# A change to a kernel

A Trainium2 kernel in raw Bass. Each change is traced through the code before it is run; then its result is given, and at the end why.

## The inputs

From the reference program:

~~~python
D_MODEL = 1024
BATCH = 1
SEQ = 256
DEPTH = 1
D_MIX = D_MODEL
RWKV_WIDTH = D_MIX // 2
RWKV_HEAD_DIM = 64
RWKV_HEADS = RWKV_WIDTH // RWKV_HEAD_DIM
DECAY_LORA = 64
ICLR_LORA = 64
GATE_LORA = 128
GLA_V_WIDTH = D_MIX - RWKV_WIDTH
GLA_HEADS = 4
GLA_DV = GLA_V_WIDTH // GLA_HEADS
GLA_DK = GLA_DV // 2
GLA_K_WIDTH = GLA_HEADS * GLA_DK
GLA_GATE_LORA = 16
GLA_TAU = 16.0
GLA_CHUNK = 16
N_GROUPS = 4
EXPERTS_PER_GROUP = 8
N_EXPERTS = N_GROUPS * EXPERTS_PER_GROUP
TOP_K = 2
D_EXPERT = 512
MOE_BLOCK = 128
RMS_EPS = 1e-6
RWKV_GN_EPS = 64e-5
RWKV_SPLITS = (RWKV_WIDTH, RWKV_WIDTH, RWKV_WIDTH, DECAY_LORA, DECAY_LORA, ICLR_LORA, ICLR_LORA, GATE_LORA)
GLA_SPLITS = (GLA_K_WIDTH, GLA_K_WIDTH, GLA_V_WIDTH, GLA_GATE_LORA, GLA_GATE_LORA, GLA_V_WIDTH)
RWKV_COLS = sum(RWKV_SPLITS)
D_IN_PROJ = RWKV_COLS + sum(GLA_SPLITS)
DEPTH_2 = 2
N_EVEN = (DEPTH_2 + 1) // 2
N_ODD = DEPTH_2 // 2
Q_BLOCK = 128
EPS = 1e-6
SB_HEADS = 8
SB_HEAD_DIM = 64
MLA_HEADS = 8
def setup_inputs(seed=0):
    out = dict(first_inputs(seed))
    for name, value in second_inputs(seed + 1).items():
        if name != "x":
            out[name + "_2"] = value
    return out
def setup_inputs(seed=0):
    import zlib
    import numpy as np
    out = dict(_drawn_inputs(seed))
    spreads = {}
    factors = {'rw_ln_b': 4.122,
     'moe_b_coarse': 3.5,
     'moe_b_fine': 3.016,
     'att_q_latent_norm_2': 5.425,
     'att_kv_latent_norm_2': 3.754,
     'att_q_norm_2': 3.385,
     'att_k_norm_2': 4.162,
     'ssm_norm_2': 42.958,
     'ssm_a_re_2': 200.0,
     'dffn_norm_2': 5.68,
     'moe_norm_2': 4.348,
     'ssm_a_im_2': 2.9,
     'ssm_log_dt_2': 2.913,
     'ssm_b_re_2': 2.863,
     'ssm_b_im_2': 3.255,
     'ssm_c_re_2': 2.995,
     'ssm_c_im_2': 2.827}
    for name, (base, spread) in spreads.items():
        noise = np.random.default_rng([zlib.crc32(name.encode()), seed]).standard_normal(out[name].shape)
        drawn = base * np.exp(spread * noise) if base else spread * noise
        out[name] = jnp.asarray(drawn.astype(out[name].dtype))
    for name, factor in factors.items():
        out[name] = (out[name] * factor).astype(out[name].dtype)
    return out
~~~

## The kernel

This version passes the check below. Parts that the changes do not touch are left out, as marked.

~~~python
from contextlib import ExitStack
import numpy as np
import concourse.bass as bass
from concourse import mybir
F32 = mybir.dt.float32
ALU = mybir.AluOpType
ACT = mybir.ActivationFunctionType
AXX = mybir.AxisListType.X
P = 128
T = 256
TT = T // P
D = 1024
KT = D // P
CH = 64
NCH = T // CH
HD = 64
NH = 8
# ... lines 18 to 22 left out
W = NH * HD
# ... lines 24 to 35 left out
N_E1, F1 = 32, 512
N_E2, F2 = 8, 3584
FC = 512
NFC = F2 // FC
CAP = P
HALF = CAP // 2
QUART = CAP // 4
THIRDS = 3 * QUART
ROOM = (CAP, THIRDS, THIRDS) + (HALF,) * 5
WIDE = sum(w > HALF for w in ROOM)
UNITS = N_E2 * NFC
PAR = {}
_n = 0
for _name, _c in (("ln1", 8), ("mu", 15), ("w0", 8), ("a0", 8), ("k_k", 4), ("k_a", 4), ("r_k", 4), ("gb", 4),
                  ("ln2", 8), ("att", 8), ("qlat", 2), ("kvlat", 1), ("dffn", 8), ("ssm", 8), ("moe", 8),
# ... lines 51 to 61 left out
def constants():
# ... lines 63 to 81 left out
    k["iota"] = np.tile(np.arange(CAP), (P, 1))
# ... lines 83 to 103 left out
        self.at, n = {}, 0
# ... lines 105 to 129 left out
def block_kernel(nc, a, out):
    ctx = ExitStack()
    with ctx:
        def sb(name, shape, dt=F32, stack=None):
            return (stack or ctx).enter_context(nc.sbuf_tensor(name, shape, dt))
# ... lines 135 to 141 left out
        hT = sb("hT", [P, KT, T])
        st = sb("st", [P, 96])
        wr = sb("wr", [P, KT, 48])
        slot = [sb(f"slot{i}", [P, KT, FC]) for i in range(3)]
# ... lines 146 to 163 left out
        gla = ExitStack()
        qkT = sb("qkT", [P, 4, T], stack=gla)
        Vg = sb("Vg", [P, TT, W], stack=gla)
        glT = sb("glT", [32, T], stack=gla)
        gw2 = sb("gw2", [32, DIRS, T], stack=gla)
        ogs = sb("ogs", [P, TT, W], stack=gla)
# ... lines 170 to 182 left out
        Yg = sb("Yg", [P, TT, W], stack=gla)
        Yq = sb("Yq", [P, TT, W], stack=gla)
        gla.close()
        rw = ExitStack()
        LN = sb("LN", [P, TT, NH, 2, CH], stack=rw)
        MQ = sb("MQ", [P, TT, NH, 2, CH], stack=rw)
        TAM = sb("TAM", [P, TT, NH, P], stack=rw)
        AR = sb("AR", [P, 4, TT, 2, P], stack=rw)
        BK = sb("BK", [P, 2, 4, T], stack=rw)
        BKh = sb("BKh", [P, 2, 4, T], stack=rw)
        Rf = sb("Rf", [P, TT, 4, P], stack=rw)
# ... lines 194 to 206 stand in the diff
        omka = sb("omka", [P, 4], stack=rw)
        mus = sb("mus", [P, 2, 15], stack=rw)
        bon = sb("bon", [P, TT, NH], stack=rw)
        headk = sb("headk", [P, 4, 2], stack=rw)
        Pc = sb("Pc", [P, DIRS, 4 * NCH], stack=rw)
        Yr = xn[:, :, 0:W]
        flat1 = slot[1][:].rearrange("p a b -> p (a b)")
        AM = flat1[:, 0:2048].rearrange("p (t h c) -> p t h c", t=TT, h=NH)
        BKt = flat1[:, 2048:4096].rearrange("p (t i w) -> p t i w", t=TT, i=2)
        X, XT, WM = [sca[:, i, :].rearrange("p (t h c) -> p t h c", t=TT, h=NH) for i in range(3)]
        flat0, flat2, flath = [x[:].rearrange("p a b -> p (a b)") for x in (slot[0], slot[2], hT)]
# ... lines 218 to 220 left out
        scad = ([sca[:, i, :] for i in range(3)], [flath[:, 0:1024], flath[:, 1024:2048], flat2[:, 2048:3072]])
        gate_ = pT[:, 4:8, :].rearrange("p a b -> p (a b)").rearrange("p (t w) -> p t w", t=TT)
        gain_ = pT[:, 8:12, :].rearrange("p a b -> p (a b)").rearrange("p (t w) -> p t w", t=TT)
        more_ = kk[:, :, :].rearrange("p a b -> p (a b)").rearrange("p (t w) -> p t w", t=TT)
        kkn = Rf[:, :, :, :].rearrange("p a b c -> p (a b c)")
        rw.close()
        slot += [sb(f"slot{i}", [P, KT, FC]) for i in range(3, 6)]
        att = ExitStack()
        sqkT = sb("sqkT", [P, 8, T], stack=att)
        sV = sb("sV", [P, TT, W], stack=att)
# ... lines 231 to 242 left out
        flat_q = wq_up[:, :, :].rearrange("p a b -> p (a b)")
        pair_of = lambda x: x.rearrange("p (h c) -> p h c", h=2)
        sp_, la = pair_of(flat_q[:, 0:6 * P]), pair_of(flat_q[:, 6 * P:12 * P])
        lf = pair_of(wkv_up[:, 0:6 * P])
        wT = pair_of(kh[:, :, :, :].rearrange("p t h c -> p (t h c)")[:, 0:6 * P])
        mz, mp = pair_of(xn[:, 0, 0:6 * P]), pair_of(xn[:, 1, 0:6 * P])
        pTt = pair_of(lat[:, :, :].rearrange("p a b -> p (a b)")[:, 0:6 * P])
        att.close()
        ssm = ExitStack()
        spare = sb("dense_part", [P, 10, T], stack=ssm)
        uT = sb("uT", [P, 4, STEP, NSTEP], stack=ssm)
        par16 = sb("par16", [P, 24, 16], stack=ssm)
        rot = sb("rot", [P, 2, 16, NSTEP], stack=ssm)
        bL = sb("bL", [P, STEP, 4, 2, P], stack=ssm)
        cL = sb("cL", [P, 16, 2, STEP + 1, 32], stack=ssm)
        lagged = sb("lagged", [P, 4, STEP, P], stack=ssm)
        yT = hT[:, 0:4, :]
        fours = xn[:, :, :].rearrange("p s (j t) -> p (s j) t", j=2)
        halves_of = lambda x, j: x.rearrange("p (j t) -> p j t", j=j)
        bN = flat3(uT).rearrange("p (j k i) -> p j k i", j=16, k=2)
        cT = flat3(rot)[:, 0:1024].rearrange("p (j k i) -> p j k i", j=16, k=2)
        lamF = flat3(lagged)[:, 0:3 * 512].rearrange("p (m t) -> p m t", m=3)
        dec4 = con[:, C0["levf"][0]:C0["levf"][0] + 16 * NSTEP].rearrange("p (j c) -> p j c", j=16)
        spare_ = spare[:, :, :].rearrange("p (m a) b -> p m (a b)", a=2)
        by_part = lambda x: x.rearrange("p (k q c) -> p k q c", k=2, q=4)
        vcos, vsin, vin, hcos = [by_part(fours[:, i, :]) for i in range(4)]
        scanned, hsin = by_part(spare_[:, 0, :]), by_part(spare_[:, 1, :])
        latest = [by_part(spare_[:, 2 + i, :]) for i in range(2)] + \
            [by_part(hT[:, 4 + 2 * i:6 + 2 * i, :].rearrange("p a b -> p (a b)")) for i in range(2)]
        gsig = xn[:, 1, 512:1024]
        gsig2 = spare[:, 0:2, :].rearrange("p a b -> p (a b)")
        ssm.close()
        ffn = ExitStack()
        sg = sb("sg", [P, 2, T], stack=ffn)
        hact = sb("hact", [P, 2, 4, T], stack=ffn)
        lg = sb("lg", [P, TT, 36], stack=ffn)
        lm = sb("lm", [P, TT, 32], stack=ffn)
        top = sb("top", [P, TT, 8], stack=ffn)
        wexp = sb("wexp", [P, TT, N_E1], stack=ffn)
        msk = sb("msk", [P, TT, N_E1], stack=ffn)
        rank = sb("rank", [P, TT, N_E1], stack=ffn)
        cnt = sb("cnt", [P, 3], stack=ffn)
        over = sb("over", [P, 1], mybir.dt.int32, stack=ffn)
        sel = sb("sel", [P, 2, TT, CAP], stack=ffn)
        selT = sb("selT", [CAP, T], stack=ffn)
        xgT = sb("xgT", [P, 2, KT, CAP], stack=ffn)
        sgx = sb("sgx", [CAP, FC], stack=ffn)
        hsb = sb("hsb", [CAP, FC], stack=ffn)
        hTs = sb("hTs", [P, 4, CAP], stack=ffn)
        yacc = sb("yacc", [CAP, D], stack=ffn)
        packed8 = ExitStack()
        xgh = sb("xgh", [P, 2, KT, HALF], stack=packed8)
        selh = sb("selh", [P, 2, TT, CAP], stack=packed8)
        selTh = sb("selTh", [CAP, T], stack=packed8)
        yacch = sb("yacch", [CAP, FC], stack=packed8)
        hTh = hTs[:, :, :].rearrange("p a b -> p (a b)")[:, 0:4 * HALF].rearrange("p (a b) -> p a b", a=4)
        rank_o = sb("rank_o", [P, TT, N_E2], stack=packed8)
        wexp_o = sb("wexp_o", [P, TT, N_E2], stack=packed8)
        cnt8 = sb("cnt8", [P, 4, N_E2], stack=packed8)
        hot = sb("hot", [P, 2, N_E2, N_E2], stack=packed8)
        lineup = sb("lineup", [P, N_E2], mybir.dt.int32, stack=packed8)
        packed8.close()
        yq = sb("yq", [P, D], stack=ffn)
        selTq = sb("selTq", [P, T], stack=ffn)
        hTq = sb("hTq", [P, 4, QUART], stack=ffn)
        hTl = sb("hTl", [P, 4, QUART], stack=ffn)
        slot += [sb(f"slot{i}", [P, KT, FC], stack=ffn) for i in (6, 7)]
        hact_ = hact[:, :, :, :].rearrange("p a b c -> p (a b c)")
        gq, uq = hact_[0:QUART, 0:FC], hact_[0:QUART, FC:2 * FC]
        part = hact_[0:2 * QUART, 2 * FC:4 * FC].rearrange("p (a b) -> p a b", a=2)
        hq = sg[:, :, :].rearrange("p a b -> p (a b)")[0:QUART, :]
        ffn.close()
        first_in = sem("first_in")
        tables_in = sem("tables_in")
        rows_in = sem("rows_in")
        x_in = sem("x_in")
# ... lines 319 to 323 left out
        v_filled, v_emptied = sem("v_filled"), sem("v_emptied")
        s_filled, s_emptied = sem("s_filled"), sem("s_emptied")
# ... lines 326 to 348 left out
        rw_folded = sem("rw_folded")
        tile_mixed = sem("tile_mixed")
        wout_filled, wout_emptied = sem("wout_filled"), sem("wout_emptied")
        pool_own = sem("pool_own")
# ... lines 353 to 390 left out
        V = Ring(psum[0:4], v_filled, v_emptied, [
            ("ln1", 4), ("gl_z", 2)]
            + [(f"gl{d}_{n}", 2) for d in range(DIRS) for n in ("q", "h")] + [(f"gl{d}_{n}", 2) for n in ("own", "y") for d in range(DIRS)]
            + [("kk", 2)]
            + [(f"rw{d}_{n}", c) for d in range(DIRS) for n, c in (("l", 8), ("inv", len(inv_at)), ("g", 2), ("r", 2), ("o", 2), ("s", 2), ("y", 2))]
            + [("mixT", 2), ("ln2", 2), ("route1", 1), ("ln2b", 2), ("route1b", 1), ("rank1", 1),
               ("att", 4), ("lat", 2), ("q_up", 4), ("kv_up", 4), ("wout2", 3),
               ("dffn", 2), ("wout2b", 1), ("dffnb", 2), ("ffn", 4 * NFC), ("ssm", 4), ("u", 4), ("s5y", 4), ("glu", 3),
# ... lines 399 to 403 left out
        S_ = Ring(psum[4:8], s_filled, s_emptied, [
# ... lines 405 to 409 left out
            + [("ffn", 4 * NFC), ("lag", 4), ("s5in", 16), ("glu", 4)])
# ... lines 411 to 451 left out
        for n, i in (("g2", 2), ("g0", 0), ("g1", 1), ("r3", 2), ("g3", 0), ("r1", 1), ("r0", 0), ("r2", 1),
# ... lines 453 to 471 left out
        moe2 = Experts("moe2", N_E2, NFC, moe2_use, S_.at["glu"] + 3)
        class Mixed:
            def __init__(self):
# ... lines 475 to 481 left out
                half = [(k, c) for k in range(WIDE, N_E2) for c in range(NFC)]
                self.seq, due = [], 0
                for n in range(UNITS):
                    k, c = (wide if wide and n == due else half).pop(0)
                    if k < WIDE:
                        due = n + (4 if ROOM[k] == CAP and c < NFC - 1 else 2)
                    self.seq.append((k, c))
                self.at = {u: n for n, u in enumerate(self.seq)}
                self.chosen = sorted(range(N_E2), key=self.first)
# ... lines 491 to 513 left out
            def turns(self, n):
                return [k for k in range(N_E2) if self.at[k, 2] == n]
            def scatters(self, n):
                return [k for k in range(N_E2) if self.at[k, NFC - 1] + 2 == n]
# ... lines 518 to 579 left out
        def arrived(eng, name):
            i, n = loads[name]
            eng.wait_ge(slot_in[i], 16 * n)
            return slot[i]
        win = lambda i: a["w_in_tiles"][i]
        by_tile_ = lambda *names: [f"{n}{t}" for n in names for t in range(TT)]
        ROOTS = by_tile_("ln1") + ["gla", "kk"] + by_tile_("gn", "ln2", "halves") + ["lat", "heads"] + \
            by_tile_("dffn", "ssm", "moe")
        NORMS = ["ln1", "ln2", "att", "dffn", "ssm", "moe"]
        block = ctx.enter_context(nc.Block())
        @block.sync
        def _(sp):
            def load(name, src, ring=None, item=None):
# ... lines 593 to 597 left out
                sp.dma_start(slot[i][:, 0:src.shape[1], 0:src.shape[2]], src).then_inc(slot_in[i], 16)
# ... lines 599 to 604 left out
            load("g1", win(1))
# ... lines 606 to 619 left out
            def flat_slot(i):
                return slot[i][:].rearrange("p a b -> p (a b)")
# ... lines 622 to 630 left out
            g1, u1, d1 = a["moe_w_gate"], a["moe_w_up"], a["moe_w_down"]
            def weight(e, j, src):
                i = weight_slot(e, j)
                sp.dma_start(flat_slot(i), src[e]).then_inc(slot_in[i], 16)
            sp.dma_start(wr[:, :, 0:36], a["wr1"].rearrange("(t p) n -> p t n", p=P)).then_inc(router_in, 16)
            sp.dma_start(wr[:, :, 36:44], a["moe_router_2"][0].rearrange("(t p) n -> p t n", p=P)).then_inc(router_in, 16)
            sp.wait_ge(v_filled, V.at["rw0_y"] + 2)
            weight(1, 2, d1)
            sp.wait_ge(s_filled, S_.at["rw1_h"] + 2)
            weight(0, 1, u1)
# ... lines 641 to 652 stand in the diff
                    weight(e, 0, g1)
                    sp.wait_ge(gu_read, e - 1)
                    weight(e, 1, u1)
                sp.wait_ge(down_read, e - 1)
                weight(e, 2, d1)
            load("a3", a["att_w_latent"], gu_read, N_E1)
# ... lines 659 to 667 left out
            for u in range(NFC):
# ... lines 669 to 671 left out
                elif u == 1:
                    vw, sw = None, None
                    sp.wait_ge(v_filled, V.at["wout2b"] + 1)
# ... lines 675 to 694 left out
            for n in range(UNITS + 1):
                if n < UNITS:
                    k, c = mix2.seq[n]
                    if c == 0:
                        expert_of[k] = sp.value_load(lineup[0:1, k:k + 1], min_val=0, max_val=N_E2 - 1)
# ... lines 700 to 721 left out
        def _(pe):
# ... lines 723 to 740 left out
            def project_T(o, w, c, width=P):
                for k in range(KT):
                    last = mm(o, w[:, k, c:c + width], hT[:, k, :], k == 0, k == KT - 1)
                return last
            def project(o, w, t, c, n):
                for k in range(KT):
                    last = mm(o, hT[:, k, t * P:t * P + P], w[:, k, c:c + n], k == 0, k == KT - 1)
# ... lines 748 to 768 left out
            w = arrived(pe, "g1")
# ... lines 770 to 836 left out
            def lora(d):
                lo = 64 * d
                for i, (wt, src) in enumerate(((w2, 12), (a2, 13))):
                    for j in range(2):
                        b = S_.claim(pe, S_.at[f"rw{d}_lora"] + 2 * i + j)
                        for k in range(2):
                            c = (2 * j + k) * P
                            last = mm(b[:, k * T:k * T + T], wt[lo:lo + 64, c:c + P], pT[lo:lo + 64, src, :])
# ... lines 845 to 852 left out
            for j in range(2):
                b = V.claim(pe, V.at["kk"] + j)
# ... lines 855 to 887 left out
            def values():
                pe.wait_ge(shifted, 7)
                for t in range(TT):
                    b = S_.claim(pe, S_.at["vt"] + t)
                    for k in range(4):
                        last = nc.tensor.transpose(b[:, k * P:k * P + P], pT[:, 8 + k, t * P:t * P + P], ident)
                    last.then_inc(S_.filled, 1)
            def solved(d):
# ... lines 896 to 903 left out
                for l in range(2, NLEV + 1):
# ... lines 905 to 919 left out
                    if l == NLEV - 1:
# ... lines 921 to 923 left out
                        for t in range(TT):
                            b = S_.claim(pe, S_.at[f"rw{d}_v"] + t)
                            for h in range(NH):
                                for r in half:
                                    last = mm(b[r, h * 64:h * 64 + 64], MQ[r, t, h, 0, :], Vt[r, t, h * 64:h * 64 + 64])
# ... lines 929 to 947 left out
                for c, r in enumerate(half):
                    b = S_.claim(pe, S_.at[f"rw{d}_h"] + c)
                    for t in range(TT):
                        for h in range(NH):
                            q, hc = t * 256 + (h // 2) * 64, slice(h * 64, h * 64 + 64)
                            mm(b[half[h % 2], q:q + 64], BKt[r, t, 1, hc], Vt[r, t, hc], True, False)
# ... lines 954 to 962 left out
                for t in range(TT):
                    b = V.claim(pe, V.at[f"rw{d}_o"] + t)
                    for h in range(NH):
                        hc = slice(h * 64, h * 64 + 64)
                        for r in half:
                            mm(b[r, hc], MQ[r, t, h, 1, :], Vt[r, t, hc], True, False)
                            last = mm(b[r, hc], LN[r, t, h, 1, :], TAM[r, t, h, 64:128], False, True)
                    last.then_inc(V.filled, 1)
            def gates():
                pe.wait_ge(gate_in, 16)
                pe.wait_ge(lora_act, 2)
                for t in range(TT):
                    b = S_.claim(pe, S_.at["rw1_gate"] + t)
                    mm(b[:, :], pT[:, 14, t * P:t * P + P], g2[:, :]).then_inc(S_.filled, 1)
            def other_half():
                for j in range(2):
                    b = S_.claim(pe, S_.at["rw1_mixg"] + j)
                    for k in range(2):
                        for t in range(TT):
                            c = W + (2 * j + k) * P
# ... lines 983 to 997 left out
            def states(d, between):
# ... lines 999 to 1001 left out
                for i in range(2):
# ... lines 1003 to 1012 left out
                    between(i)
# ... lines 1014 to 1066 left out
            def expert_hidden(parity, loaded, hid, vn, blocks, at=None):
                vf, ve, vp = hid
                i = 3 * parity if at is None else at
                gate, up = slot[i:i + 2]
# ... lines 1071 to 1077 left out
            def expert_down(parity, loaded, hid, out_, vn, sn, norm=None):
                vf, ve, vp = hid
                sf, se, sp_ = out_
                down = slot[3 * parity + 2][:].rearrange("p a b -> p (a b)").rearrange("p (t n) -> p t n", t=4)
# ... lines 1082 to 1108 left out
            def gathered(x):
                def hidden(bank, b, half, parity, arrived_, at=None):
                    j = (3 * parity if at is None else at) + half
                    pe.wait_ge(slot_in[j], 16 * arrived_)
                    for q in range(KT):
                        last = mm(psum[bank % 4][:, :], xgT[:, b, q, :], slot[j][:, q, :], q == 0, q == KT - 1)
                    last.then_inc(x.x_filled, 1)
                def gather(n, b, bank):
                    for j in range(2):
# ... lines 1118 to 1120 left out
                        for k in range(4):
                            c = (4 * j + k) * P
                            for t in range(TT):
                                last = mm(o[:, k * CAP:k * CAP + CAP], xn[:, t, c:c + P], sel[:, b, t, :],
                                          t == 0, t == 1)
                        last.then_inc(x.x_filled, 1)
                def turn_hidden(n, bank, up_item):
                    pe.wait_ge(x.x_emptied, up_item + 1)
                    o = psum[bank % 4]
                    for f in range(4):
                        last = nc.tensor.transpose(o[:, f * CAP:f * CAP + CAP], hsb[:, f * P:f * P + P], ident)
                    last.then_inc(x.x_filled, 1)
                def down_proj(n, c, parity, arrived_, before):
                    j = 3 * parity + 2
                    w = slot[j][:].rearrange("p a b -> p (a b)").rearrange("p (t n) -> p t n", t=4)
# ... lines 1136 to 1139 left out
                    for h in range(2):
                        for f in range(4):
                            last = mm(psum[4 + h][:, :], hTs[:, f, :], w[:, f, h * 512:h * 512 + 512],
# ... lines 1143 to 1210 left out
            def packed(x):
                m, ring = mix2, mix2.ring
                def weights(n, j):
                    s = 3 * (n % 2) + j
                    pe.wait_ge(slot_in[s], 16 * (x.used[s] + n // 2 + 1))
                    return slot[s]
                def hidden(n, part):
# ... lines 1218 to 1226 left out
                    if ROOM[k] == CAP:
                        w = weights(n, part)
                        o = ring.claim(pe, ring.at["hid", n]) if part else psum[7]
                        for q in range(KT):
                            last = mm(o[:, :], xgT[:, b, q, :], w[:, q, :], q == 0, q == KT - 1)
                        last.then_inc(ring.filled if part else m.gate_filled, 1)
                        return
                    if ROOM[k] == THIRDS and part == 0:
                        gate, up = weights(n, 0), weights(n, 1)
                        for q in range(KT):
                            for i in range(4):
                                c_ = slice(QUART * min(i, 2), QUART * min(i, 2) + QUART)
                                last = mm(psum[7][QUART * i:QUART * i + QUART, :], xgT[:, b, q, c_],
                                          (up if i == 3 else gate)[:, q, :], q == 0, q == KT - 1)
                        last.then_inc(m.gate_filled, 1)
                        return
                    if ROOM[k] == THIRDS:
                        o, up = ring.claim(pe, ring.at["hid", n]), slot[3 * (n % 2) + 1]
                        for q in range(KT // 2):
                            for i in range(2):
                                last = mm(o[HALF * i:HALF * i + HALF, :], xgT[:, b, q + KT // 2 * i, 0:HALF],
                                          up[:, q + KT // 2 * i, :], q == 0, q == KT // 2 - 1)
# ... lines 1249 to 1257 left out
                    for q in range(4 * part, 4 * part + 4):
                        for h in range(2):
                            last = mm(o[64 * h:64 * h + 64, :], xgh[:, b, q, :], slot[s + h][:, q, :],
                                      q == 0, q == KT - 1)
# ... lines 1262 to 1270 left out
                def down_proj(n):
# ... lines 1272 to 1277 left out
                    if ROOM[k] == CAP:
                        for h in range(2):
                            for f in range(4):
                                last = mm(psum[4 + h][:, :], hTs[:, f, :], w[:, f, h * 512:h * 512 + 512],
# ... lines 1282 to 1284 left out
                    elif ROOM[k] == THIRDS:
                        for f in range(4):
                            for i in range(4):
                                c_ = slice(QUART * min(i, 2), QUART * min(i, 2) + QUART)
                                last = mm(psum[4][QUART * i:QUART * i + QUART, :], hTs[:, f, c_],
# ... lines 1290 to 1293 left out
                        for f in range(2):
                            for i in range(2):
                                last = mm(psum[5][HALF * i:HALF * i + HALF, :], hTs[:, f + 2 * i, 0:HALF],
# ... lines 1297 to 1299 left out
                    else:
                        if c == 0 and lane:
                            pe.wait_ge(m.yh_emptied, lane)
                        for f in range(4):
                            for h in range(2):
                                last = mm(psum[6][64 * h:64 * h + 64, :], hTh[:, f, :],
# ... lines 1306 to 1311 left out
                def scatter(k):
# ... lines 1313 to 1317 left out
                    for j in range(4):
# ... lines 1319 to 1323 left out
                        else:
                            r = slice(64 * c, 64 * c + 64)
                            last = mm(o[:, :], selTh[r, t * P:t * P + P], yacch[r, :])
                        last.then_inc(ring.filled, 1)
                def turn_choice(k):
                    o = ring.claim(pe, ring.at["selT", k])
                    src, r = (sel, ROOM[k]) if m.wide(k) else (selh, CAP)
# ... lines 1331 to 1350 left out
            def quads(x):
                m, ring = quads1, quads1.ring
                def weights(e, j):
                    pe.wait_ge(slot_in[weight_slot(e, j)], weight_load(e, j))
                    return slot[weight_slot(e, j)]
                def hidden(e):
# ... lines 1357 to 1361 left out
                    for q in range(KT // 2):
                        for i in range(4):
                            k = q + KT // 2 * (i // 2)
                            last = mm(o[QUART * i:QUART * i + QUART, :], xgT[:, g % 2, k, c], w[i % 2][:, k, :],
                                      q == 0, q == KT // 2 - 1)
# ... lines 1367 to 1425 left out
            def gather_mixed(k):
# ... lines 1427 to 1429 left out
                src, width = sel if m.wide(k) else selh, ROOM[k]
                per = KT // m.banks_of(k)
# ... lines 1432 to 1569 left out
            hid, out_ = (V.filled, V.emptied, V.at["ffn"]), (S_.filled, S_.emptied, S_.at["ffn"])
            for u in range(NFC + 1):
                if u < NFC:
                    expert_hidden(u % 2, arrivals(u), hid, V.at["ffn"] + 4 * u, (0,))
                if u:
                    expert_down((u - 1) % 2, arrivals(u - 1), hid, out_, V.at["ffn"] + 4 * u - 4, S_.at["ffn"] + 4 * u - 4,
                                "ssm" if u == NFC else None)
                if u < NFC:
                    expert_hidden(u % 2, arrivals(u), hid, V.at["ffn"] + 4 * u, (1, 2, 3))
# ... lines 1579 to 1588 left out
            turn("ssm", 1)
            turned("ssm")
# ... lines 1591 to 1632 left out
            gl = [slot[loads[n][0]][:].rearrange("p a b -> p (a b)").rearrange("p (t n) -> p t n", t=4)
# ... lines 1634 to 1650 left out
        def _(act):
# ... lines 1652 to 1729 left out
            f(pT[:, 12, :], pT[:, 12, :], ACT.Tanh).then_inc(lora_act, 1)
# ... lines 1731 to 1733 left out
            root("kk", kkn, kkn)
# ... lines 1735 to 1739 left out
            for d in range(DIRS):
# ... lines 1741 to 1745 left out
                if d == 0:
                    for t in range(TT):
                        empty(S_.at["vt"] + t, (Vt[:, t, :], whole, 1.0))
                    rates(1)
                    act.wait_ge(shifted, 8)
                    f(pT[:, 14, :], pT[:, 14, :], ACT.Sigmoid).then_inc(lora_act, 1)
# ... lines 1752 to 1802 left out
            def quads(x):
                m, ring = quads1, quads1.ring
                def hid(e, n, before):
# ... lines 1806 to 1810 left out
                    f(part[:, 0, :], b[2 * QUART:CAP, :], ACT.Copy).then_inc(m.hid_copied, 1)
                    act.wait_ge(m.gate_sum, n)
                    f(sgx[0:QUART, :], gq[:, :], ACT.Silu).then_inc(m.silu, 1)
                for e in range(N_E1):
# ... lines 1815 to 1824 left out
                    f(part[:, 1, :], b[2 * QUART:CAP, :], ACT.Copy).then_inc(m.y_copied, 1)
# ... lines 1826 to 1889 left out
            for u in range(NFC):
                gates(V.at["ffn"], V.at["ffn"] + 4 * u, 0, V.filled, V.emptied, silu_done)
# ... lines 1892 to 1902 left out
            for t in range(TT):
                root(f"ssm{t}", st[:, 6 + t:7 + t], st[:, 4 + t:5 + t])
# ... lines 1905 to 1924 left out
            def packed(x):
                m, ring = mix2, mix2.ring
                for n, (k, c) in enumerate(m.seq):
# ... lines 1928 to 1937 left out
                    if ROOM[k] == THIRDS:
                        b = ring.take(act, ring.at["hid", n])
                        f(part[:, 0, :], b[HALF:CAP, :], ACT.Copy).then_inc(m.up_copied, 1)
            either(act, moe2, True, dense, packed)
        @block.gpsimd
        def _(pool):
# ... lines 1944 to 1950 left out
            def keys(d, o):
# ... lines 1952 to 1955 left out
                do(mul(o, o, pT[:, 4:8, :]))
# ... lines 1957 to 1975 left out
            own(mul(AR[:, :, :, 1, :], AR[:, :, :, 1, :], by_tile(pT[:, 0:4, :])))
# ... lines 1977 to 1991 left out
            do(mul(a_, a_, kk[:, :, :]))
            pool.wait_ge(cum_exp, 10)
            own(mul(ARd[1][:, :, :, 0, :], ARd[1][:, :, :, 0, :], by_tile(kk[:, :, :])))
            own(mul(ARd[1][:, :, :, 1, :], ARd[1][:, :, :, 1, :], by_tile(pT[:, 0:4, :])))
# ... lines 1996 to 2000 left out
            own(mul(kds[:, :, :], kds[:, :, :], pT[:, 0:4, :]))
# ... lines 2002 to 2006 left out
            over_tiles = lambda r: r.unsqueeze(1).to_broadcast([P, TT, W])
# ... lines 2008 to 2011 left out
            mul(gain_, gate_, over_tiles(row("ln_w"))).then_inc(rw_folded, 1)
            S_.landed(pool, S_.at["rw1_bonus"])
            for t in range(TT):
                own(mul(heads(more_)[:, t], heads(Vt)[:, t], bon[:, t, :].unsqueeze(2).to_broadcast([P, NH, HD])))
            own.settle()
            do(gps.tensor_tensor(more_, more_, over_tiles(row("ln_b")), ALU.add))
            mul(more_, more_, gate_).then_inc(rw_folded, 1)
        @block.vector
        def _(dve):
# ... lines 2021 to 2187 left out
            signal(tt(xn[:, :, W:D], Yg[:, :, :], ogs[:, :, :], ALU.mult), mixed, 1)
            def shift(i):
# ... lines 2190 to 2194 left out
                for k in range(m):
                    c = 2 * j + k
                    own(ts(pT[:, c, :], x[:, k, 1:T + 1], mus[:, 0, c:c + 1], ALU.mult))
                own.settle()
                for k in range(m):
                    c = 2 * j + k
                    ins = stt_(pT[:, c, :], both[:, k, :], mus[:, 1, c:c + 1], pT[:, c, :], ALU.mult, ALU.add)
# ... lines 2202 to 2207 left out
            for k in range(4):
                own(ts(kk[:, k, :], pT[:, 4 + k, :], pcol("k_k", k), ALU.mult))
            own.settle()
            tt(BK[:, 0], kk[:, :, :], kk[:, :, :], ALU.mult).then_inc(kk_sq, 1)
            shift(3)
            for j in range(2):
                b = V.take(dve, V.at["kk"] + j)
# ... lines 2215 to 2228 left out
            by_chunk = sca[:, 2, :].rearrange("p (k s) -> p k s", s=CH)
            own(tt(flat(BK[:, 1]), sca[:, 2, :], sca[:, 0, :], ALU.subtract))
# ... lines 2231 to 2235 left out
            rooted_("kk")
            do(vec.reciprocal(kkn, kkn))
            do(tt(flat(kk[:, :, :]), flat(kk[:, :, :]), kkn, ALU.mult))
            dve.wait_ge(rw_kd, 1)
            do(tt(sca[:, 1, :], sca[:, 1, :], flat(kk[:, :, :]), ALU.mult))
            dve.wait_ge(cum_exp, 3)
            own(tt(AR[:, :, :, 0, :], AR[:, :, :, 0, :], kk[:, :, :].rearrange("p k (t c) -> p k t c", t=TT), ALU.mult))
            dve.wait_ge(rw_kd, 3)
            own(tt(flat(BKh[:, 0]), flat(BKh[:, 0]), sca[:, 1, :], ALU.mult))
            own(tt(flat(BK[:, 0]), flat(BK[:, 0]), sca[:, 1, :], ALU.mult))
# ... lines 2246 to 2249 left out
            for d in range(DIRS):
# ... lines 2251 to 2313 left out
                for t in range(TT):
                    for e, b in enumerate(two):
                        lo, hi = 0, P
                        if order[0] // 2 == t:
                            lo, hi = (0, 64) if order[0] % 2 else (64, P)
                        o = Yr[lo:hi, t, :].rearrange("p (k e c) -> p k e c", k=4, e=2)[:, :, e, :]
                        last = tt(o, b[lo:hi, t * 256:t * 256 + 256].rearrange("p (k c) -> p k c", k=4), o, ALU.add)
                        if t == TT - 1:
# ... lines 2322 to 2328 stand in the diff
                do(vec.tensor_reduce(sums_of(t), yh[:, t], AXX, ALU.add))
                do(ts(sums_of(t), sums_of(t), 1.0 / HD, ALU.mult))
                do(tt(yh[:, t], yh[:, t], per_head(48, t), ALU.subtract))
            def spreads(t):
                do(tt(squares[:, t], yh[:, t], yh[:, t], ALU.mult))
                do(vec.tensor_reduce(sums_of(t), squares[:, t], AXX, ALU.add))
                mean_square(f"gn{t}", sums_of(t), sums_of(t), HD, GN_EPS)
            def finished(t):
# ... lines 2337 to 2339 left out
                if t == 0:
                    dve.wait_ge(rw_folded, 2)
# ... lines 2342 to 2402 left out
            def unit_out(out_, sn, credit, weight, added=None):
                sf, se, sp_ = out_
                dve.wait_ge(se, sn + credit)
                for t in range(TT):
                    for c in range(2):
# ... lines 2408 to 2410 left out
                        stt_(o, b[:, :], weight(t), o, ALU.mult, ALU.add).then_inc(se, 1)
# ... lines 2412 to 2415 left out
            def unit(hid, out_, n, sn, credit, silus, parity, weight):
# ... lines 2417 to 2419 left out
                unit_out(out_, sn, credit, weight)
            def dense(x):
                dve.sem_inc(x.hid_emptied, 4)
                dve.sem_inc(x.out_emptied, 4)
                if x is moe2:
                    for u, (k, c) in enumerate(mix2.seq):
                        unit((x.hid_filled, x.hid_emptied, 0, x.dense_silu), (x.out_filled, x.out_emptied, 0),
                             4 * u, 4 * u, 4, 4 * u, u % 2, lambda t: wexp_o[:, t, k:k + 1])
# ... lines 2428 to 2436 left out
            def gathered(x):
# ... lines 2438 to 2444 left out
                def places(n, bank, b):
                    for j in range(2):
                        take(n + j)
                        for k in range(4):
                            c = 4 * j + k
                            ins = ts(xgT[:, b, c, :], psum[(bank + j) % 4][:, k * CAP:k * CAP + CAP], pcol(gain, c),
# ... lines 2451 to 2465 left out
                def one(i, k, base, first, last):
# ... lines 2467 to 2472 left out
                    for c in range(x.nfc):
# ... lines 2474 to 2476 left out
                        if f"hT{c}" in at:
                            take(base + at[f"hT{c}"])
                            vec.tensor_copy(hTs[:, :, :].rearrange("p a b -> p (a b)"),
# ... lines 2480 to 2499 left out
                vec.tensor_copy(hTs[:, :, :].rearrange("p a b -> p (a b)"),
# ... lines 2501 to 2504 left out
            def packed(x):
                m, ring = mix2, mix2.ring
                def places(k):
                    dst, width = xgT if m.wide(k) else xgh, ROOM[k]
                    per = KT // m.banks_of(k)
# ... lines 2510 to 2514 left out
                def turned_hidden(n):
                    b = ring.take(dve, ring.at["hT", n])
                    w = ROOM[m.seq[n][0]]
                    if m.wide(m.seq[n][0]):
                        vec.tensor_copy(hTs[:, :, 0:w], b[:, 0:4 * w].rearrange("p (f c) -> p f c", f=4)
                                        ).then_inc(ring.emptied, 1)
                    else:
                        vec.tensor_copy(flat(hTh), b[:, 0:4 * HALF]).then_inc(ring.emptied, 1)
                def gated(n):
# ... lines 2524 to 2526 left out
                    if w == CAP:
                        tt(hsb[:, :], b[:, :], sgx[:, :], ALU.mult).then_inc(ring.emptied, 1)
                    elif w == THIRDS:
                        c = sum(ROOM[k] == THIRDS for k, _ in m.seq[:n + 1])
                        tt(hsb[HALF:w, :], psum[7][w:CAP, :], sgx[HALF:w, :], ALU.mult)
                        dve.wait_ge(m.up_copied, c)
                        signal(tt(part[:, 1, :], b[0:HALF, :], part[:, 0, :], ALU.add), m.up_sum, c)
                        tt(hsb[0:HALF, :], part[:, 1, :], sgx[0:HALF, :], ALU.mult).then_inc(ring.emptied, 1)
                    else:
                        tt(hsb[0:HALF, :], b[HALF:CAP, :], sgx[0:HALF, :], ALU.mult).then_inc(ring.emptied, 1)
                    dve.sem_inc(gu_read, 1)
                def outputs(n):
                    k, c = m.seq[n]
                    lane = m.lane(k)
                    if ROOM[k] == THIRDS:
                        dve.wait_ge(m.y_filled, 2 * lane + 1)
                        vec.tensor_copy(yacc[0:THIRDS, 0:512], psum[4][0:THIRDS, :])
                        vec.tensor_copy(yacc[HALF:THIRDS, 512:1024], psum[4][THIRDS:CAP, :]).then_inc(m.y_emptied, 1)
                        dve.wait_ge(m.y_filled, 2 * lane + 2)
                        o = yacc[0:HALF, 512:1024]
                        signal(vec.tensor_copy(o, psum[5][0:HALF, :]), m.y_half, sum(w == THIRDS for w in ROOM[:k + 1]))
                        tt(o, psum[5][HALF:CAP, :], o, ALU.add).then_inc(m.y_emptied, 1)
# ... lines 2549 to 2552 left out
                    else:
                        dve.wait_ge(m.yh_filled, m.lane(k) + 1)
                        vec.tensor_copy(yacch[:, :], psum[6][:, :]).then_inc(m.yh_emptied, 1)
                    dve.sem_inc(down_read, 1)
                def add(k):
                    for j in range(4):
# ... lines 2559 to 2561 left out
                        stt_(o, b[:, :], wexp_o[:, t, k:k + 1], o, ALU.mult, ALU.add).then_inc(ring.emptied, 1)
# ... lines 2563 to 2565 left out
                def turned_choice(k):
                    b = ring.take(dve, ring.at["selT", k])
                    dst, r = (selT, ROOM[k]) if m.wide(k) else (selTh, CAP)
# ... lines 2569 to 2661 left out
            def in_order(b):
                n = N_E2
                iota = cst("iota")[:, 0:n]
                key, pos, spare = cnt8[:, 1, :], cnt8[:, 2, :], cnt8[:, 3, :]
                do(vec.tensor_copy(cnt8[:, 0, :], b[:, 2 * n:3 * n]))
                do(stt_(key, cnt8[:, 0, :], float(n), iota, ALU.mult, ALU.subtract))
                do(tt(hot[:, 0], tiled(key, n), spread(key, n), ALU.is_gt))
                do(vec.tensor_reduce(pos, hot[:, 0], AXX, ALU.add))
                do(tt(hot[:, 0], tiled(pos, n), spread(iota, n), ALU.is_equal))
                own(tt(hot[:, 1], hot[:, 0], tiled(iota, n), ALU.mult))
                own(ts(spare, cnt8[:, 0, :], HALF + 0.5, ALU.is_ge))
                own(ts(pos, cnt8[:, 0, :], THIRDS + 0.5, ALU.is_ge))
                own.settle()
                own(vec.tensor_reduce(key, hot[:, 1], AXX, ALU.add))
                own(vec.tensor_reduce(cnt[:, 1:2], spare, AXX, ALU.add))
                own(vec.tensor_reduce(cnt[:, 2:3], pos, AXX, ALU.add))
                own.settle()
                vec.tensor_copy(lineup[:, :], key).then_inc(lined_up, 1)
                own(ts(cnt[:, 1:2], cnt[:, 1:2], WIDE + 0.5, ALU.is_ge))
                do(ts(cnt[:, 2:3], cnt[:, 2:3], sum(w == CAP for w in ROOM) + 0.5, ALU.is_ge))
                do(tt(cnt[:, 1:2], cnt[:, 1:2], cnt[:, 2:3], ALU.max))
                do(ts(cnt[:, 1:2], cnt[:, 1:2], 2.0, ALU.mult))
            def by_order():
                n = N_E2
                for src, dst in ((rank, rank_o), (wexp, wexp_o)):
                    for t in range(TT):
                        do(tt(hot[:, 1], hot[:, 0], tiled(src[:, t, 0:n], n), ALU.mult))
                        do(vec.tensor_reduce(dst[:, t, :], hot[:, 1], AXX, ALU.add))
                    if dst is rank_o:
# ... lines 2691 to 2700 left out
            def choose_mixed(k):
                m = mix2
                dst, width, copies = (sel, ROOM[k], 1) if m.wide(k) else (selh, HALF, 2)
                for t in range(TT):
                    for i in range(copies):
                        ins = ts(dst[:, m.lane(k) % 2, t, i * width:i * width + width], cst("iota")[:, 0:width],
                                 rank_o[:, t, k:k + 1], ALU.is_equal)
                ins.then_inc(m.sel_ready, 1)
            def ranks(k, x, item):
# ... lines 2710 to 2719 left out
                if x is moe2:
                    do(ts(cnt[:, 0:1], cnt[:, 0:1], CAP + 0.5, ALU.is_ge))
# ... lines 2722 to 2726 left out
                signal(stt_(over[:, :], cnt[:, 0:1], CAP + 0.5, cnt[:, 1:2], ALU.is_ge, ALU.add), route_known, k)
# ... lines 2728 to 3027 left out
            def dense_added(t, c):
                sum_squares(t, c)
                if (t, c) == (0, 1):
                    first_normed("ssm")
                if (t, c) == (1, 0):
                    turned_tile("ssm", 0)
            hid, out_ = (V.filled, V.emptied, V.at["ffn"], silu_done), (S_.filled, S_.emptied, S_.at["ffn"])
            for u in range(NFC + 1):
                if u < NFC:
                    unit_hidden(hid, V.at["ffn"] + 4 * u, 4 * u, u % 2, (0,))
                if u:
                    unit_out(out_, S_.at["ffn"] + 4 * u - 4, 0, lambda t: 1.0, dense_added if u == NFC else None)
                if u < NFC:
                    unit_hidden(hid, V.at["ffn"] + 4 * u, 4 * u, u % 2, (1, 2, 3))
# ... lines 3042 to 3044 left out
            dve.wait_ge(S_.emptied, S_.at["ffn"] + 4 * NFC)
            last_normed("ssm")
            turned_tile("ssm", 1)
# ... lines 3048 to 3124 left out
def across(w, width=FC):
# ... lines 3126 to 3128 left out
def along(w):
    e, k, n = w.shape
    return w.reshape(e * (k // FC), 4, P, n).transpose(0, 2, 1, 3).reshape(-1, P, 4 * n)
# ... lines 3132 to 3204 left out
~~~

## The check

Each version is built for the chip and then run in the instruction-level simulator with its race detector on. The run must end, and the outputs must be finite and agree with the reference within bounds. A version can fail by a data race, a semaphore race, a deadlock, NaN or inf, wrong values, a read of memory that it has not written, or a refusal by the build. The simulator fills memory that was never written with NaN and refuses most reads of bytes that still belong to an earlier tile.

## Change 1, to the kernel above

~~~diff
--- before.py
+++ after.py
@@ -194,13 +194,13 @@
         GT = sb("GT", [P, NCH, 4, HD], stack=rw)
         Hc = sb("Hc", [P, NCH, 4, HD], stack=rw)
         S = sb("S", [P, NCH, 4, HD], stack=rw)
+        Vt = sb("Vt", [P, TT, W], stack=rw)
+        kk = sb("kk", [P, 4, T], stack=rw)
+        pT = sb("pT", [P, 15, T], stack=rw)
         kds = sb("kds", [P, 4, T], stack=rw)
-        Vt = sb("Vt", [P, TT, W], stack=rw)
         sca = sb("sca", [P, 3, 4 * T], stack=rw)
-        kk = sb("kk", [P, 4, T], stack=rw)
         w2 = sb("w2", [P, W], stack=rw)
         a2 = sb("a2", [P, W], stack=rw)
-        pT = sb("pT", [P, 15, T], stack=rw)
         raw = sb("raw", [P, 2, 2, T + 2], stack=rw)
         g2 = raw[:, 0].rearrange("p a b -> p (a b)")[:, 0:W]
         both = xn[:, 0, 0:2 * T].rearrange("p (a b) -> p a b", a=2)
@@ -641,12 +641,12 @@
             sp.wait_ge(v_filled, V.at["rw1_o"] + 2)
             weight(1, 0, g1)
             weight(1, 1, u1)
+            weight(N_E1 - 1, 0, g1)
+            weight(N_E1 - 1, 1, u1)
             sp.wait_ge(mixed, 2)
             sp.wait_ge(wout_filled, 4)
             weight(0, 0, g1)
             weight(0, 2, d1)
-            weight(N_E1 - 1, 0, g1)
-            weight(N_E1 - 1, 1, u1)
             for e in range(2, N_E1):
                 if e < N_E1 - 1:
                     sp.wait_ge(gate_read, e - 1)
@@ -2322,7 +2322,7 @@
                             last.then_inc(V.emptied, 1)
                 V.landed(dve, V.at[f"rw{d}_y"] + 1)
             yh = Yr.rearrange("p t (h c) -> p t h c", h=NH)
-            squares = sca[:, 0, :].rearrange("p (t h c) -> p t h c", t=TT, h=NH)
+            squares = Vt[:, :, :].rearrange("p t (h c) -> p t h c", h=NH)
             per_head = lambda o, t: spread(st[:, o + 8 * t:o + 8 * t + 8], HD)
             sums_of = lambda t: st[:, 48 + 8 * t:56 + 8 * t]
             def centred(t):
~~~

### Trace

1. The hunks, in order.
 - Hunk 1 reorders tensors of the `rw` stack: `Vt`, `kk` and `pT` move ahead of `kds` and `sca`. Sizes and total are unchanged.
 - Hunk 2 moves `weight(N_E1 - 1, 0, g1)` and `weight(N_E1 - 1, 1, u1)` above `sp.wait_ge(mixed, 2)` and `sp.wait_ge(wout_filled, 4)`. They now follow only `v_filled >= V.at["rw1_o"] + 2` and the earlier SP waits.
 - Hunk 3 moves the scratch `squares` from `sca[:, 0]` to `Vt`.

2. Addresses, in bytes per partition from the `rw` base. LN, MQ, TAM, AR, BK and BKh take 8192 each (0 to 49152). Rf, GT, Hc and S take 4096 each, ending at 65536. Old order: kds 65536, Vt 69632, sca 73728, kk 86016, w2 90112, a2 92160, pT 94208, raw 109568. New order: Vt 65536, kk 69632, pT 73728 to 89088, kds to 93184, sca to 105472, w2 to 107520, a2 to 109568, then raw at 109568 again. Everything from `raw` on keeps its address, and space does not grow.

3. What do slots 6 and 7 cover? Slots 3 to 5 (16384 each) fill 0 to 49152 and `ffn` follows. sg, hact and the small routing tensors reach about 60832; sel 62880, selT 63904, xgT 72096, sgx 74144, hsb 76192, hTs 78240, yacc 82336. `packed8` is closed, so yq ends at 86432, selTq 87456, hTq 87968 and hTl 88480. Slot 6 is about 88480 to 104864 and slot 7 about 104864 to 121248. Small padding does not change the picture.
 Slot 6 now lies on the last 608 bytes of pT (in plane 14), kds and most of sca. Slot 7 lies on sca's tail, w2, a2, raw, omka, mus, bon, headk and Pc. raw ends at 113696, and the small tensors after it need under 1 KiB, so `bon` and `Pc` are well inside slot 7.

4. Which slots do the expert 31 loads use? The body of `weight_slot` is left out. The loop skips gate and up for e = 31 (`if e < N_E1 - 1`), and the two slots declared last in `ffn` fit that pair. The layout change fits as well: kk and pT 4 to 11, which hold `more_`, `gate_` and `gain_`, move out of slot 6's way.

5. Are those values safe from the early load? `gate_` and `gain_` are in pT planes 4 to 11, ending at 73728 + 12288 = 86016, below slot 6. `more_` is kk, ending at 73728. These close by address. Plane 14 and g2 are read by `gates()`; its place in PE order is left out, so it stays open.

6. Is `bon` dead once `rw1_o` is filled? Pool runs `S_.landed(pool, S_.at["rw1_bonus"])`, then `own(mul(heads(more_)[:, t], heads(Vt)[:, t], bon[:, t, :]...))` for t = 0 and 1. Its completion is published to others by the last printed operation, `mul(more_, more_, gate_).then_inc(rw_folded, 1)`, which brings rw_folded to 2. The printed `rw1_o` matmuls depend on MQ, Vt, LN and TAM, none of them a product of this Pool work. SP waits on v_filled, a PE count, and no printed edge takes it past Pool's read of bon. Before the change, `mixed >= 2` stood in front, downstream of DVE's finish and its `dve.wait_ge(rw_folded, 2)`. Now the DMA into slot 7 may write bon while Pool reads it.

7. Is `Pc` a second victim? The V ring places `rw1_s` after `rw1_o`, and states run later. The lines reading Pc are left out, so this remains a possible further overlap.

8. Does `squares` in Vt have its own ordering? PE's last printed Vt reads are in `rw1_o`, filled before `rw1_y`, whose banks DVE takes and reads ahead of its `V.landed`. That side closes. Pool's `heads(Vt)[:, t]` is the other reader. `spreads(t)` does `do(tt(squares[:, t], yh[:, t], yh[:, t], ALU.mult))`, a write of Vt. The wait `dve.wait_ge(rw_folded, 2)` is in `finished(t)` for t = 0, which consumes what `spreads(0)` computed and so comes after it. `rw_folded >= 1` would not help: the gain_ increment precedes the Vt reads. The earlier scratch sca had no such late Pool reader in the printed code. DVE writing Vt[:, 0] against Pool reading it is unordered, and this does not depend on `weight_slot`. The Trainium skill (architecture page) says engines run in parallel and synchronize only through semaphores.

9. Other effects. Both slots are loaded once before use and still receive the same increments, so counts and progress are intact and no deadlock arises. `squares` has the same shape, dtype and memory, with legal DVE operands. Vt was filled in whole by ACT, so no unwritten read appears.

10. Forecast: two unordered pairs stand, DVE's `squares` write against Pool's read of Vt, and the early slot 7 load against Pool's read of bon. The first rests wholly on printed lines. Values may come out right on a kind schedule, but the race detector should report the missing edge. A left-out wait in DVE's tail could close only the first.

Verdict before the run: it fails with a data race (chance of passing: 8 in 100).

### Result

The version failed with a data race.

~~~text
RaceCondition: Single-core race (core 0)
WRITE(slot7) without proper synchronization with prior op READ(bon) which is Pool instruction #34, but this WRITE is only synchronized with Pool instructions through #32. The current op is SDMA packets on HWDGE queue of SP (qSPDynamicHW) engines 0,1,2,3,4,5,6,7,8,9,10,11,12,13,14,15 (#26 on engine 0).
Prior Instruction I-11622 :  PL TensorTensor wait:S[s_emptied]>=52 out=[dt.float32@kk_set:[[1024, 128], [1, 512]]] in=[dt.float32@Vt_set:[[1024, 128], [1, 512]], dt.float32@bon_set:[[16, 128], [1, 8], [0, 64]]] op=AluOpType.mult  update:S[pool_own]++1
Current Instruction I-90 :  SP DMACopy out=[dt.float32@slot7_set:[[4096, 128], [1, 4096]]] in=[dt.float32@in_moe_w_up_set+16252928:[[4096, 128], [1, 4096]]] queue=qSPDynamicHW mode=Copy oob_is_err=True cce_op=AluOpType.bypass single_packet=False ant_dge_precooked=True  update:S[slot_in7]+=16
~~~

## Trying a fix

Step 6 found this: SP's `slot7` DMA (I-90) is unordered after Pool's `bon` read (#34, I-11622); its knowledge of Pool stops at #32. SP needs `rw_folded` 2. Steps 7 and 8 leave `Pc` and `squares` in `Vt`; `rw1_y` and the same Pool count order those.

~~~diff
--- before.py
+++ after.py
@@ -642,4 +642,6 @@
             weight(1, 0, g1)
             weight(1, 1, u1)
+            sp.wait_ge(v_filled, V.at["rw1_y"] + 2)
+            sp.wait_ge(rw_folded, 2)
             weight(N_E1 - 1, 0, g1)
             weight(N_E1 - 1, 1, u1)
@@ -2331,4 +2333,5 @@
                 do(tt(yh[:, t], yh[:, t], per_head(48, t), ALU.subtract))
             def spreads(t):
+                dve.wait_ge(rw_folded, 2)
                 do(tt(squares[:, t], yh[:, t], yh[:, t], ALU.mult))
                 do(vec.tensor_reduce(sums_of(t), squares[:, t], AXX, ALU.add))
~~~

Pool's second `rw_folded` increment follows its settled reads of `bon` and `Vt`, so both new waits order them. The `rw1_y` count likely covers the state work that reads `Pc`. Addresses and load counts stay, and the loads still precede `mixed`. Pool's printed tail waits for nothing that DVE makes in `spreads`, so a deadlock is unlikely. The main risk is a left-out late reader of `sca` or another tensor under slots 6 and 7. Chance of passing: 80 in 100.

The patched version passed the check.

The run confirms the patched version as a whole, in the simulator and not on a chip. The `rw_folded` wait on SP cures the named fault. The early expert 31 loads give up overlap with the `rw1_y` stage and Pool's folds. No hunk ran alone: that `rw1_y` orders the reads of `Pc` is a guess at left-out lines, and the DVE wait is not proven needed. Declaring `bon` before `pT` would take it out of slot 7.

## Why change 1 failed

The deciding rule comes from the message and the Trainium skill's architecture page: engines order only through semaphores, and unsynchronized access to the same memory is a real hazard. In the first kernel the loads' later position, behind `mixed` and `wout_filled`, protected `bon`; `squares` lay in `sca`, which the printed Pool tail does not read. A chip could read expert weights as `bon`; not run.

The trace in hindsight. The forecast was right, and step 6 decided it. Step 10 overstates in "The first rests wholly on printed lines": the calls of `spreads` and `finished` are left out, and the same step allows that a left-out wait could close that pair.

Step 4 inferred the slots from the left-out `weight_slot`; the message settles that the expert 31 up load goes to slot 7. Step 9's count claim rests on the same left-out code.

The overlaps in steps 5 (plane 14, `g2`) and 7 (`Pc`) are not settled one by one; the patched version passed with waits on `rw1_y` and `rw_folded` in front of both loads. The pair in step 8, `squares` in `Vt` against Pool's read, was never reported by a run. The patched version keeps `squares` in `Vt` and orders it with a DVE wait on `rw_folded`.

To carry over. When a prefetch into a slot that aliases closed-stack tensors is moved above a wait, list every tensor under the slot by byte range and check that a remaining wait covers the last read or write on each engine, Pool's small operands included.
